# A change to a kernel

A Trainium2 kernel in raw Bass. Each change is traced through the code before it is run; then its result is given, and at the end why.

## The inputs

From the reference program:

~~~python
D_MODEL = 1024
BATCH = 1
SEQ = 256
DEPTH = 2
PLE_DIM = 256
HEAD_DIM = 128
MIX_WIDTH = D_MODEL
N_HEADS_A = MIX_WIDTH // (2 * HEAD_DIM)
A_QK_DIM = HEAD_DIM // 2
A_V_DIM = HEAD_DIM
N_HEADS_B = MIX_WIDTH // (2 * HEAD_DIM)
N_HEADS_C = MIX_WIDTH // HEAD_DIM
ROPE_THETA = 500000.0
ROPE_FRACTION = 4
QBLK = 128
DILATED_PATTERNS = ((128, 1), (512, 4), (2048, 16))
FORGET_BIAS_INIT = 2.0
RMS_EPS = 1e-6
N_EVEN = (DEPTH + 1) // 2
N_ODD = DEPTH // 2
A_QK_WIDTH = N_HEADS_A * 2 * A_QK_DIM
A_V_WIDTH = N_HEADS_A * A_V_DIM
B_WIDTH = N_HEADS_B * HEAD_DIM
EVEN_IN = 2 * A_QK_WIDTH + A_V_WIDTH + 3 * B_WIDTH + N_HEADS_B + MIX_WIDTH
ODD_IN = 4 * MIX_WIDTH
GRID_W = 64
CTX_LEN = 256
HEAD_DIM_2 = 64
A_HEADS = (D_MODEL // HEAD_DIM_2) // 2
A_KV_HEADS = 2
A_WIDTH = A_HEADS * HEAD_DIM_2
B_HEADS = (D_MODEL // HEAD_DIM_2) // 2
B_WIDTH_2 = B_HEADS * HEAD_DIM_2
DECAY_LORA = 64
ICLR_LORA = 64
GATE_LORA = 128
C_HEADS = D_MODEL // HEAD_DIM_2
C_KV_HEADS = 4
def setup_inputs(seed=0):
    out = dict(first_inputs(seed))
    for name, value in second_inputs(seed + 1).items():
        if name != "x":
            out[name + "_2"] = value
    return out
def setup_inputs(seed=0):
    import zlib
    import numpy as np
    out = dict(_drawn_inputs(seed))
    spreads = {}
    factors = {'norm_g': 4.308,
     'b_forget': 64.0,
     'qn_a': 8.0,
     'kn_a': 8.0,
     'qn_b': 8.0,
     'kn_b': 8.0,
     'lam_q1': 8.0,
     'lam_q2': 2.767,
     'subln_g': 8.0,
     'qn_c': 8.0,
     'kn_c': 8.0,
     'b_mod_2': 11.476,
     'q_gain_2': 64.0,
     'k_gain_2': 64.0,
     'rwkv_w2_2': 5.659,
     'rwkv_a0_2': 3.381,
     'rwkv_a2_2': 2.744,
     'rwkv_k_k_2': 64.0,
     'rwkv_k_a_2': 59.576,
     'rwkv_gn_w_2': 64.0,
     'rwkv_gn_b_2': 64.0,
     'sink_2': 177.449,
     'ctx_2': 5.187,
     'c_ctx_2': 5.608,
     'ffn_in_2': 4.73,
     'ffn_out_2': 4.756,
     'rwkv_r_k_2': 8.0,
     'odd_w_in_2': 8.0,
     'odd_w_out_2': 8.0}
    for name, (base, spread) in spreads.items():
        noise = np.random.default_rng([zlib.crc32(name.encode()), seed]).standard_normal(out[name].shape)
        drawn = base * np.exp(spread * noise) if base else spread * noise
        out[name] = __import__('jax').numpy.asarray(drawn.astype(out[name].dtype))
    for name, factor in factors.items():
        out[name] = (out[name] * factor).astype(out[name].dtype)
    return out
~~~

## The kernel

This version passes the check below. Parts that the changes do not touch are left out, as marked.

~~~python
from contextlib import ExitStack
import numpy as np
import concourse.bass as bass
from concourse import mybir
ALU = mybir.AluOpType
ACT = mybir.ActivationFunctionType
F32 = mybir.dt.float32
F32R = mybir.dt.float32r
I32 = mybir.dt.int32
AX_X = mybir.AxisListType.X
P = 128
D = 1024
KC = D // P
SEQ = 256
CTX = 256
TOK = SEQ + CTX
COLS = 256
# ... lines 18 to 20 left out
SPLITS = 2
LAST_SPLITS = 5
EARLY = 3
OUT_FIRST = 4
WARM = 9
PAIR_LAG = 2
AHEAD = 3
D_FF = 2816
FFC = D_FF // P
# ... lines 30 to 39 left out
class Unit:
    def __init__(self, scores, parts, outs, dst, bufs, mask=None, mask_at=0, extra=0, minus=False):
        self.scores, self.parts, self.outs, self.dst, self.bufs = scores, parts, outs, dst, bufs
        self.mask, self.mask_at, self.minus = mask, mask_at, minus
        self.width = sum(width for _, _, width, _ in scores)
        self.keys = self.width - extra
# ... lines 46 to 134 left out
    at, out = 0, {}
# ... lines 136 to 139 left out
def schedule(s):
    for layer in range(2):
# ... lines 142 to 146 left out
    s["barrier"]()
    s["norm"]("split", (0, 0), TOK)
    s["ffn"](0, 0, TOK)
    s["barrier"]()
    s["norm"]("mixed", (0, 3), TOK)
    s["blend"](0)
    s["barrier"]()
    s["recurrence"]()
    s["barrier"]()
    s["project_parts"](TOK)
    s["barrier"]()
    s["norm"]("split", (0, 6), TOK)
    s["ffn"](0, 1, TOK)
    s["barrier"]()
    s["norm"]("split", (1, 0), TOK)
    s["ffn"](1, 0, TOK)
# ... lines 163 to 169 stand in the diff
    s["ffn"](1, 1, SEQ)
    s["barrier"]()
    s["norm"]("final", 0, SEQ)
    s["store"]()
# ... lines 174 to 179 left out
        self.slot, self.taken = 0, 0
# ... lines 181 to 193 left out
    halves = [("v", tile, m, j) for j, tile in enumerate(mixer["v"]) for m in range(2)]
# ... lines 195 to 200 left out
def mixer_order(layer):
    for h in range(32):
# ... lines 203 to 207 left out
        for what, later in (("rope", 12), ("stat", 10), ("root", 11), ("square", 9)):
# ... lines 209 to 211 left out
        if h in UNIT_AFTER[layer]:
            yield "unit", UNIT_AFTER[layer].index(h)
        if h == SILU_AFTER[layer]:
            yield "silu", 0
        yield "products", h
# ... lines 217 to 230 stand in the diff
        evicted = [0, 2, 3, 4, 5, 9, 10, 11, 12]
        places = (("rope", 3), ("stat", 1), ("root", 2), ("square", 0))
        pairs = [6 + n for n in range(12)] + [18, 19, 20]
    else:
        main = [("values", 0)] + [("half", n) for n in range(10)]
# ... lines 236 to 238 left out
    for at, item in enumerate(main + [("none", 0)]):
# ... lines 240 to 245 left out
        for what, later in places:
            for i, begun in enumerate(evicted):
                if begun + later == at:
                    yield what, i
# ... lines 250 to 255 stand in the diff
def weight_order():
    order = []
# ... lines 258 to 285 left out
    names = "start norm barrier recurrence store".split()
# ... lines 287 to 291 left out
def ffn_halves(order, n):
    halves = []
    for at, (name, which, j) in enumerate(order):
# ... lines 295 to 297 left out
        elif name == "ffn_out" and which == n:
            part, j = j
            halves += [Half("out", at, m, *FF_OUT_PARTS[part], 2 * j + m) for m in range(2)]
    return halves
def blend_halves(order, layer):
    halves = []
    for name, j in BLENDS[layer]:
        at = order.index((name, 0, j))
# ... lines 306 to 309 left out
        elif name == "w_in_r":
            halves += [Half("shift", at, m, 0, KC, 2 * j + m) for m in range(2) if 2 * j + m < 15]
# ... lines 312 to 319 stand in the diff
        self.n = 0
    def next(self):
        self.n += 1
        return (self.n - 1) % BANKS, (self.n - 1) // BANKS
# ... lines 324 to 327 left out
        before = self.seen.get(name, 0)
        self.seen[name] = before + more
        return before
def build(nc, ins, out):
    order = weight_order()
    with ExitStack() as ctx:
# ... lines 334 to 336 left out
        def sem(name):
            if name not in sems:
                sems[name] = ctx.enter_context(nc.semaphore(name))
            return sems[name]
        psum = [ctx.enter_context(nc.psum_tensor(f"bank{b}", [P, 512], F32)) for b in range(BANKS)]
# ... lines 342 to 347 left out
        w_hi = sb("w_hi", [P, SPLITS, KC, P], F32R)
        w_lo = sb("w_lo", [P, SPLITS, KC, P], F32R)
# ... lines 350 to 365 left out
        lam = sb("lam", [P, 8])
# ... lines 367 to 371 left out
        def param(name, k=0, n=1):
            a, _ = par_at[name]
            return par[:, a + k:a + k + n]
# ... lines 375 to 381 left out
        parts_of_x, parts_of_w = ([P, KC, TOK], F32R), ([P, SPLITS, KC, P], F32R)
# ... lines 383 to 391 left out
        with ExitStack() as stack:
            common = phase("mix", {"const": f(two_n), "small": f(s2_n), "o": f(KC, TOK)}, stack)
            ph3 = phase("rec", {"r": f(4, TOK), "k": f(4, TOK), "v": f(4, TOK), "lora": f(3, TOK), "temps": f(8, TOK),
                                "own": f(4, 2 * TOK), "more": f(8, TOK), "bt1": f(4, TOK),
                                "vt": f(4, 512), "total": f(2, 2, 4, 4)})
            ph2 = phase("mix_in", {"before": f(15, TOK), "x_hi": parts_of_x, "x_lo": parts_of_x, "w_hi": parts_of_w, "w_lo": parts_of_w,
                                   "q": f(4, TOK), "k": f(1, TOK), "v": f(4, P), "pT": f(2, 512)})
            ph2["p"] = hn[:, 0:6, :]
            mixed = [ph2]
            for ph in (ph2, ph3):
                ph.update(common)
# ... lines 403 to 416 stand in the diff
                return [ph5[name][:, chunks, :].rearrange("p c (k m) -> p (c k) m", m=P) for name in ("h_hi", "h_lo")]
            return w_hi[:, n % SPLITS], w_lo[:, n % SPLITS]
        def last_half(n):
            s = n % LAST_SPLITS
# ... lines 421 to 426 stand in the diff
            return ring[h.tile % RING][:].rearrange("p (c k m) -> p c k m", k=2, m=COLS)[:, 0:h.nk // 2, :, h.m * P:(h.m + 1) * P]
        y_sum = hn[:, 4:8, :]
# ... lines 429 to 437 left out
        def s2(name):
            return pick(ph2["small"], s2_at, name)
        def c4(name):
            return pick(ph4["const"], win_at, name)
        def mixer_steps(layer):
            def pair(tensor, c, *how):
                return Step(tensor[:, c:c + 2, :].rearrange("p c t -> p (c t)"), SEQ, *how)
            steps = []
# ... lines 446 to 475 left out
        half_cols = [slice(0, SEQ), slice(SEQ, TOK)]
# ... lines 477 to 522 left out
        def units_of(kind):
# ... lines 524 to 556 left out
            elif kind == "gqa":
                for j in range(4):
                    for t in range(2):
                        cols = slice(t * P, (t + 1) * P)
                        for half in range(2):
                            rows = slice(64 * half, 64 * half + 64)
                            sc = [(ph2["q"][rows, j, cols], ph2["k"][rows, 0, k0:k0 + SEQ], SEQ, []) for k0 in (0, SEQ)]
                            pv = [(kt, ph2["v"][:, kt, rows]) for kt in range(4)]
                            us.append(Unit(sc, 1, [(64 * half, 64, pv)], ph2["o"][:, j, cols].unsqueeze(1), bufs=ph2))
            elif kind == "gqa_ctx":
                for g in range(2):
                    for t in range(2):
                        cols = slice(SEQ + t * P, SEQ + (t + 1) * P)
                        for half in range(2):
                            rows = slice(64 * half, 64 * half + 64)
                            sc, outs = [], []
# ... lines 573 to 576 left out
            else:
                for j in range(8):
                    for t in range(2):
                        cols = slice(t * P, (t + 1) * P)
                        for half in range(2):
                            rows = slice(64 * half, 64 * half + 64)
                            kv = 2 * (j // 4) + half
                            head = 4 * kv + j % 4
# ... lines 585 to 591 stand in the diff
        def wkv_pairs(direction):
            return [2, 3, 0, 1] if direction == 0 else [3, 2, 1, 0]
# ... lines 594 to 628 left out
        def decays(hf):
            sums = [[("sums", d, hf, n) for n in range(5 + d)] for d in range(2)]
            products = [[("decay", d, hf, n) for n in range(6)] for d in range(2)]
            return sums, products
        def readout(hf):
# ... lines 634 to 636 left out
            for g in range(2):
                yield ("normed", hf, g)
                yield ("affine", hf, g)
            for g in range(2):
# ... lines 641 to 647 stand in the diff
            out, before = list(readout(1)), len(late)
            for k, step in enumerate(wkv_order()):
                if step != ("state", 3, 1):
                    yield ("scan", *step)
# ... lines 652 to 660 left out
        def by_head(h):
            return slice(h * C, (h + 1) * C)
# ... lines 663 to 702 left out
        def _(pe):
# ... lines 704 to 711 left out
            def take_bank():
                b, use = turns.next()
                if use:
                    pe.wait_ge(bank_free[b], use)
                return psum[b], bank_full[b]
            done_tiles, last_product = [0], [0]
            def take_tile():
                n = tile_no[0]
                tile_no[0] += 1
                if done_tiles[0]:
                    b, use = last_product[0] % BANKS, last_product[0] // BANKS
                    pe.wait_ge(bank_full[b], use + 1)
                    pe.nop().then_inc(sem("tile_used"), done_tiles[0])
                    done_tiles[0] = 0
                pe.wait_ge(slot_loaded[n % RING], 16 * (n // RING + 1))
                return ring[n % RING]
            def release_tile(product=None):
                done_tiles[0] += 1
                last_product[0] = turns.n - 1 if product is None else product
# ... lines 731 to 734 left out
            def start():
                pe.wait_ge(sem("lam_products"), 1)
                bank, full = take_bank()
                pe.matmul(bank[:, 0:2], ones[0:64, :], lam[0:64, 0:2], start=True, stop=True).then_inc(full, 1)
# ... lines 739 to 749 left out
            sums, sums_base = [], [0]
# ... lines 751 to 763 left out
            def wait_normed(kc):
                pe.wait_ge(sem("normed"), tally.seen.get("normed", 0) - KC + kc + 1)
            def norm_and_count(kind, which, tok, summed=None):
# ... lines 767 to 792 stand in the diff
                if c == 0:
                    out_base[:] = [tally("w_split", KC), tally("o_split", KC)]
                h = parts_out[c]
                pe.wait_ge(sem("w_split"), out_base[0] + c + 1)
# ... lines 797 to 800 left out
            def out_part(bank, c, kc, tok):
                high, low = mixed_half(0)(c)
                if c == 0:
                    pe.wait_ge(sem("o_split"), out_base[1] + kc + 1)
                hi, lo = ph2["x_hi"][:, kc, 0:tok], ph2["x_lo"][:, kc, 0:tok]
# ... lines 806 to 809 left out
                if kc == 0 and c > 0:
                    mm.then_inc(sem("w_used"), 1)
                return pe.matmul(bank[:, 0:tok], low[:, kc, :], hi, start=False, stop=kc == KC - 1)
            out_base = []
            def project_parts(tok):
                for c, h in enumerate(parts_out):
# ... lines 816 to 822 left out
                    for kc in range(OUT_FIRST if c == 0 else 0, KC):
                        if c == KC - 1 and kc == KC - 2:
                            sum_squares(KC - 2, tok)
# ... lines 826 to 840 stand in the diff
                steps = blend_steps(layer)
                norms, scores = head_norms(steps), attention_pairs(units)
                b_r = tally("heads_roped", sum(st.rope is not None for st in steps))
# ... lines 844 to 847 left out
                def k_and_values():
                    (bank, full), (v_bank, v_full) = take_bank(), take_bank()
                    keep_busy(bank)
                    pe.wait_ge(sem("w_split"), b_w + 1)
                    tile_no[0] = halves[0].tile + 1
                    w = ring[halves[0].tile % RING]
                    high, low = mixed_half(layer)(0)
                    held["v"] = (turns.n - 1) % BANKS, (turns.n - 1) // BANKS
                    for kc in range(KC):
                        wait_normed(kc)
                        hi, lo = mixed[layer]["x_hi"][:, kc, :], mixed[layer]["x_lo"][:, kc, :]
# ... lines 859 to 870 left out
                def dense(n):
                    h = halves[n]
                    pe.wait_ge(sem("w_split"), b_w + n + 1)
# ... lines 874 to 887 left out
                            mm.then_inc(sem("w_used"), 1)
# ... lines 889 to 1144 left out
                            pe.wait_ge(sem("w_split"), b_w + n + 1)
# ... lines 1146 to 1154 left out
                            mm.then_inc(sem("w_used"), 1)
# ... lines 1156 to 1161 left out
                    pe.wait_ge(sem("w_split"), b_w + n + 1)
# ... lines 1163 to 1194 left out
                            mm.then_inc(sem("w_used"), 1)
# ... lines 1196 to 1414 left out
            schedule(dict(
                start=start, norm=norm_and_count, blend=blend, project=project, project_parts=project_parts, mixer=mixer, leave=leave,
                barrier=barrier, ffn=ffn, recurrence=recurrence, store=store))
        @block.scalar
        def _(act):
            turns, tally = Turns(), Tally()
# ... lines 1421 to 1426 left out
            def full_bank():
                b, use = turns.next()
                act.wait_ge(bank_full[b], use + 1)
                return psum[b], bank_free[b]
            def wait_read(free):
                act.wait_ge(free, (turns.n - 1) // BANKS + 1)
            def start():
# ... lines 1434 to 1437 left out
                bank, free = full_bank()
                nc.scalar.activation(lam[:, 2:4], bank[:, 0:2], ACT.Exp).then_inc(free, 1)
# ... lines 1440 to 1451 stand in the diff
            out_used = [0]
            def out_high(kc, tok):
                nc.scalar.activation(ph2["x_hi"][:, kc, 0:tok], ph2["o"][:, kc, 0:tok], ACT.Copy).then_inc(sem("o_hi_ready"), 1)
# ... lines 1455 to 1459 left out
            def project_parts(tok):
# ... lines 1461 to 1478 left out
                        act.wait_ge(bank_free[b], use + 1)
                        square(c - 1, tok)
# ... lines 1481 to 1497 stand in the diff
                    link(nc.scalar.activation(step_of[d][hf][:, m, :], rate[d][hf][:, m, :], ACT.Identity,
                                              scale=param("k_a", m), bias=less[:, m:m + 1]))
            def exps(d, hf):
# ... lines 1501 to 1506 left out
            def blend(layer):
                halves, units = parts_of[layer], blend_units(layer)
                used = tally("w_used", len(halves) - 1)
                norms, scores = head_norms(blend_steps(layer)), attention_pairs(units)
                def dense(n):
                    h = halves[n]
                    if h.kind == "shift":
# ... lines 1514 to 1516 left out
                        nc.scalar.activation(rec_chunks[h.c], bank[:, :], ACT.Copy, scale=keep[:, h.c:h.c + 1]).then_inc(sem("kept"), 1)
# ... lines 1518 to 1522 left out
                    else:
                        nc.scalar.activation(ph2[h.kind][:, h.c, :], bank[:, :], ACT.Copy).then_inc(free, 1)
                        wait_read(free)
                def values():
                    for half in range(2 if layer else 1):
                        bank, free = full_bank()
                        v = ph4["v"][:, 2 * half:2 * half + 2, :] if layer else ph2["v"][:, :, :]
                        nc.scalar.activation(v.rearrange("p t c -> p (t c)"), bank[:, :], ACT.Copy).then_inc(free, 1)
# ... lines 1531 to 1534 left out
                def lora():
# ... lines 1536 to 1538 left out
                    nc.scalar.activation(ph3["lora"][:, 0, :], ph3["lora"][:, 0, :], ACT.Tanh).then_inc(sem("lora_ready"), 1)
                    nc.scalar.activation(ph3["lora"][:, 2, :], ph3["lora"][:, 2, :], ACT.Sigmoid)
                def feature(what, *how):
# ... lines 1542 to 1549 left out
                    elif what == "exps":
                        exps(*how)
                shifted = {}
# ... lines 1553 to 1558 stand in the diff
                        values()
                    elif what == "pair":
# ... lines 1561 to 1567 left out
            def barrier():
# ... lines 1569 to 1572 left out
            def exp_and_ln():
                if table[0] != "natural_log_exp_and_others":
                    table[0] = "natural_log_exp_and_others"
                    act.preload_act_table_set(table[0])
            def other_table():
                table[0] = None
            roots, sums = [0], []
            def root_of_sums(r, tok):
                b, use = sums[-1]
                act.wait_ge(bank_full[b], use + 1)
                nc.scalar.activation(r, psum[b][:, 0:tok], ACT.Ln, scale=1.0 / D, bias=param("eps")).then_inc(sem("sums_read"), 1)
                act.wait_ge(sem("sums_read"), len(sums))
# ... lines 1585 to 1590 left out
            def square(c, tok):
                if c >= 4:
                    act.wait_ge(sem("square_taken"), taken[0] + c - 3)
                nc.scalar.activation(squares[c % 4][:, 0:tok], x[:, c, 0:tok], ACT.Square).then_inc(sem("squares"), 1)
# ... lines 1595 to 1605 stand in the diff
                act.wait_ge(slot_loaded[h.tile % RING], 16 * (h.tile // RING + 1))
                if n >= LAST_SPLITS:
                    act.wait_ge(sem("w_used"), used + n - LAST_SPLITS + 1)
                nc.scalar.activation(last_half(n)[0][:, 0:h.nk // 2], raw_last(h), ACT.Copy).then_inc(sem("w_hi_ready"), 1)
            def norm_stage(kind, which, tok, summed):
# ... lines 1611 to 1627 left out
                if kind in ("split", "mixed"):
                    layer, v = which
                    b = tally("x_scaled", KC)
                    for kc in range(KC):
# ... lines 1632 to 1639 left out
                        nc.scalar.activation(x_hi[:, kc, 0:tok], hn[:, kc, 0:tok], ACT.Copy).then_inc(sem("x_hi_ready"), 1)
# ... lines 1641 to 1656 left out
            def attention(us):
# ... lines 1658 to 1660 left out
                def step(i):
                    if i < n:
                        b, use = turns.next()
                    if 2 <= i < n + 2:
                        u = us[i - 2]
                        bank, free = full_bank()
                        nc.scalar.activation(u.bufs["pT"][:, (i - 2) % 2, 0:u.width], bank[:, 0:u.width], ACT.Copy).then_inc(sem("pT_ready"), 1)
                        act.wait_ge(sem("pT_ready"), b_t + i - 1)
                        act.nop().then_inc(free, 1)
                    if i < n:
# ... lines 1671 to 1673 left out
                        for k in range(u.parts):
                            last = nc.scalar.activation(u.bufs["p"][:, i % 3, k * w:(k + 1) * w], psum[b][:, k * w:(k + 1) * w], ACT.Exp,
                                                        bias=stats[:, i % 4, k:k + 1],
                                                        accum_out=stats[:, i % 4, 2 + k:3 + k])
                        last.then_inc(bank_free[b], 1)
                        act.wait_ge(bank_free[b], use + 1)
                        act.nop().then_inc(sem("exp_ready"), 1)
                    if i >= 3:
# ... lines 1682 to 1686 left out
                        nc.scalar.activation(u.dst, bank[p0:p0 + dv, 0:k * P].rearrange("p (k t) -> p k t", k=k),
                                             ACT.Copy).then_inc(free, 1)
                return step, came_out
            def attention_pairs(us):
                n = len(us) // 2
                b_max = tally("pair_max", 2 * n)
                lag, slots = PAIR_LAG, 2 * PAIR_LAG + 2
                def step(i):
                    taken = [turns.next() for _ in range(2)] if i < n else []
                    if i >= lag + 1:
# ... lines 1697 to 1703 stand in the diff
                            bank, free = full_bank()
                            nc.scalar.activation(u.bufs["pT"][:, e, 0:u.keys], bank[:, 0:u.keys], ACT.Copy).then_inc(free, 1)
                    for e, (b, _) in enumerate(taken):
                        u, at = us[2 * i + e], (2 * i + e) % 4
                        act.wait_ge(sem("pair_max"), b_max + 2 * i + e + 1)
                        w = u.width // u.parts
                        for k in range(u.parts):
                            last = nc.scalar.activation(u.bufs["p"][:, (2 * i + e) % slots, k * w:(k + 1) * w],
                                                        psum[b][:, k * w:(k + 1) * w], ACT.Exp, bias=stats[:, at, k:k + 1],
                                                        accum_out=stats[:, at, 2 + k:3 + k])
                        last.then_inc(bank_free[b], 1)
                return step
            def mixer(layer):
# ... lines 1717 to 1724 left out
                def dense(h):
# ... lines 1726 to 1728 left out
                    if kind == "v":
                        nc.scalar.activation(ph1["v"][:, m, c * COLS:(c + 1) * COLS], bank[:, 0:COLS], ACT.Copy).then_inc(free, 1)
                    elif kind == "heads":
                        nc.scalar.activation(ph1["q"][:, c, :], bank[:, 0:SEQ], ACT.Copy).then_inc(free, 1)
                    elif h <= SILU_AFTER[layer]:
                        nc.scalar.activation(ph1["z"][:, c, :], bank[:, 0:SEQ], ACT.Copy).then_inc(free, 1)
# ... lines 1735 to 1952 left out
        def _(dve):
# ... lines 1954 to 1960 left out
            def full_bank():
                b, use = turns.next()
                dve.wait_ge(bank_full[b], use + 1)
                return psum[b], bank_free[b]
            def wait_read(free):
                dve.wait_ge(free, (turns.n - 1) // BANKS + 1)
            def modulate(t, parts=range(4), products=ms2):
                layer, j = t // MOD_TILES, t % MOD_TILES
                for part in parts:
                    if part % 2 == 0:
                        dve.wait_ge(sem(f"mod_rows_in{part // 2}"), 16 * (t + 1))
                    if t in (0, MOD_AFTER_SCAN) and part == 0:
                        dve.wait_ge(sem("c_silu_ready"), 2 if t else 1)
                    dst = modv[:, layer].rearrange("p v k c -> p (v k) c")[:, 2 * j + part // 2, part % 2:part % 2 + 1]
                    link(V.scalar_tensor_tensor(products[:].rearrange("p a b -> p (a b)"), mod_rows[:, part // 2, :], 1.0,
                                                c_silu[:, part % 2, :], ALU.mult, ALU.mult, accum_out=dst))
                    if part % 2:
                        dve.nop().then_inc(sem("mod_rows_used"), 1)
                    if part == 3 and j % 4 == 3:
                        complete(layer, j // 4)
            def complete(layer, v):
                done = modv[:, layer, v]
                link(V.tensor_tensor(done, done, param("b_mod", 72 * layer + KC * v, KC).unsqueeze(2).broadcast_to([P, KC, 2]), ALU.add))
                if v in (1, 4, 7):
                    link(V.tensor_scalar(done, done, 1.0, None, ALU.add))
                if v in (2, 8):
                    link(V.tensor_scalar(done, done, 0.5, None, ALU.mult))
            def beside():
# ... lines 1989 to 1996 stand in the diff
                link(V.tensor_scalar(lam[:, 5:6], lam[:, 4:5], -LAM_INIT, None, ALU.add))
                for k, (name, by) in enumerate((("qn_a", 64 ** -0.5), ("qn_b", 128 ** -0.5), ("qn_c", 128 ** -0.5),
                                                ("q_gain", 64 ** -0.5), ("subln", 1.0 - LAM_INIT))):
                    link(V.tensor_scalar(gains[:, k:k + 1], param(name), by, None, ALU.mult))
# ... lines 2001 to 2003 left out
            def mean(v, tok, scale, eps_value):
                bank, free = full_bank()
                link(V.tensor_scalar(v, bank[:, 0:tok], scale, eps_value, ALU.mult, ALU.add))
                dve.nop().then_inc(free, 1)
                dve.nop().then_inc(sem("mean_ready"), 1)
            def mean_of_sums(v, tok):
                b, use = sums[-1]
                dve.wait_ge(bank_full[b], use + 1)
                dve.wait_ge(sem("sums_read"), len(sums))
                link(V.tensor_scalar(v, psum[b][:, 0:tok], 1.0 / D, EPS, ALU.mult, ALU.add))
                dve.nop().then_inc(bank_free[b], 1)
# ... lines 2015 to 2020 left out
            sums = []
            split_base = [0]
            def split_low(halves, n, place=split_half):
                h = halves[n]
                if n == 0:
                    split_base[0] = tally("w_hi_ready", len(halves))
                dve.wait_ge(sem("w_hi_ready"), split_base[0] + n + 1)
                high, low = place(n)
                V.tensor_tensor(low[:, 0:h.nk, :], raw_half(h), high[:, 0:h.nk, :].bitcast(F32),
                                ALU.subtract).then_inc(sem("w_split"), 1)
            def split_low_last(halves, n):
# ... lines 2032 to 2035 left out
                high, low = last_half(n)
                V.tensor_tensor(low[:, 0:h.nk // 2], raw_last(h), high[:, 0:h.nk // 2].bitcast(F32),
                                ALU.subtract).then_inc(sem("w_split"), 1)
            def norm(kind, which, tok, summed=None):
# ... lines 2040 to 2045 stand in the diff
                if kind == "split":
                    halves = halves_of[2 * which[0] + (which[1] > 0)]
                    split = split_low_last if which == (1, 6) else split_low
                b_hi = tally("x_hi_ready", KC) if kind in ("split", "mixed") else 0
                def low_part(kc):
                    dve.wait_ge(sem("x_hi_ready"), b_hi + kc + 1)
                    to = ph5 if kind == "split" else mixed[which[0]]
                    V.tensor_tensor(to["x_lo"][:, kc, 0:tok], hn[:, kc, 0:tok], to["x_hi"][:, kc, 0:tok].bitcast(F32),
                                    ALU.subtract).then_inc(sem("normed"), 1)
# ... lines 2055 to 2072 left out
            def shift(c):
# ... lines 2074 to 2078 left out
                link(V.scalar_tensor_tensor(d3[:, :, 1:SEQ], b3[:, :, 0:SEQ - 1], param("mu", c),
                                            d3[:, :, 1:SEQ], ALU.mult, ALU.add))
# ... lines 2081 to 2087 stand in the diff
                    gated_add(bank, free, layer, 5, c, tok)
            def out_low(kc, tok):
                dve.wait_ge(sem("o_hi_ready"), kc + 1)
                V.tensor_tensor(ph2["x_lo"][:, kc, 0:tok], ph2["o"][:, kc, 0:tok], ph2["x_hi"][:, kc, 0:tok].bitcast(F32),
                                ALU.subtract).then_inc(sem("o_split"), 1)
# ... lines 2093 to 2096 left out
            def project_parts(tok):
# ... lines 2098 to 2100 left out
                for c in range(KC):
                    if 2 <= c + 1 < KC:
                        split_low(parts_out, c + 1, mixed_half(0))
                    if c == 4:
                        sums.append(turns.next())
                    bank, free = full_bank()
                    gated_add(bank, free, 0, 5, c, tok)
# ... lines 2108 to 2114 stand in the diff
                    dve.nop().then_inc(sem("logs0"), 1)
                elif n == 4:
                    total = ph3["total"][:, 1, hf].rearrange("p m c -> p (m c)")
                    link(V.tensor_copy(total, inc1_chunks[:, :, C - 1]))
                    link(V.tensor_tensor(exc1_chunks, total.unsqueeze(2).broadcast_to([P, 16, C]), inc1_chunks, ALU.subtract))
                else:
                    link(V.tensor_tensor(inc, exc, sig[1][hf], ALU.add))
                    dve.nop().then_inc(sem("logs1"), 1)
            def decay(d, hf, n):
                cols = half_cols[hf]
# ... lines 2125 to 2140 left out
                else:
                    link(V.tensor_tensor(bt, bt, a, ALU.mult))
                    dve.nop().then_inc(sem(f"decayed{d}"), 1)
            def bonus_in(hf):
                cols = half_cols[hf]
                for m in range(4):
                    last = V.scalar_tensor_tensor(bonus_of[hf][:, m, :], ph3["r"][:, m, cols], param("r_k", m), ph3["k"][:, m, cols],
                                                  ALU.mult, ALU.mult)
                link(last)
# ... lines 2150 to 2156 stand in the diff
                    decay(*how)
                elif what == "bonus_in":
                    bonus_in(*how)
            def blend(layer):
                halves, units = parts_of[layer], blend_units(layer)
                norms, scores = head_norms(blend_steps(layer)), attention_pairs(units)
                if layer == 0:
                    link(V.tensor_tensor(keep[:], param("mu", 0, 15), param("mu", 15, 15), ALU.add))
                    link(V.tensor_scalar(keep[:], keep[:], -1.0, 1.0, ALU.mult, ALU.add))
# ... lines 2166 to 2172 stand in the diff
                            shift(halves[i].c)
                        else:
# ... lines 2175 to 2186 left out
            def gated_add(bank, free, layer, v, c, tok):
                parts = [(0, slice(0, SEQ)), (1, slice(SEQ, TOK))][:tok // SEQ]
                for k, cols in parts:
                    last = V.scalar_tensor_tensor(x[:, c, cols], bank[:, cols], modv[:, layer, v, c, k:k + 1],
                                                  x[:, c, cols], ALU.mult, ALU.add)
                last.then_inc(free, 1)
            def barrier():
# ... lines 2194 to 2196 left out
            def head_norms(steps):
                def chunks(st, t):
                    return t.rearrange("p (c t) -> p c t", t=st.tok)
                def step(what, i):
# ... lines 2201 to 2203 left out
                    elif what == "root":
                        done = sem("qk_normed" if st.rope else "heads_plain")
# ... lines 2206 to 2256 left out
            def attention_pairs(us):
                n = len(us) // 2
                lag, read, slots = PAIR_LAG, {}, 2 * PAIR_LAG + 2
                def largest(i):
                    read[i] = []
                    for e in range(2):
# ... lines 2263 to 2265 left out
                        src = bank[:, 0:u.width].rearrange("p (k w) -> p k w", k=u.parts)
                        if u.mask is not None:
                            part = src[:, :, u.mask_at:u.mask_at + u.mask.shape[2]]
                            link(V.tensor_tensor(part, part, u.mask, ALU.add))
                        V.tensor_reduce(stats[:, (2 * i + e) % 4, 0:u.parts], src, AX_X, ALU.max, negate=True).then_inc(sem("pair_max"), 1)
                def rescaled(i):
# ... lines 2272 to 2276 left out
                    for e in range(2):
                        for k in range(u.parts):
                            pk = u.bufs["p"][:, (2 * i + e) % slots, k * w:(k + 1) * w]
                            last = V.tensor_scalar(pk, pk, stats[:, at + e, 4 + k:5 + k], None, ALU.mult)
                    last.then_inc(sem("pair_ready"), 1)
                def step(i):
                    if i < n:
                        largest(i)
# ... lines 2285 to 2291 stand in the diff
                return step
            def mixer(layer):
# ... lines 2294 to 2308 left out
                def rope_tables():
                    magic = 1.5 * 2 ** 23
                    two_pi = 2 * np.pi
                    hi = float(np.float32(6.28125))
# ... lines 2313 to 2568 left out
    part = w[k0 * P:(k0 + nk) * P, j * COLS:(j + 1) * COLS]
# ... lines 2570 to 2573 left out
def _by_head(order, width=64):
# ... lines 2575 to 2589 left out
    order = weight_order()
# ... lines 2591 to 2650 left out
~~~

## The check

Each version is built for the chip and then run in the instruction-level simulator with its race detector on. The run must end, and the outputs must be finite and agree with the reference within bounds. A version can fail by a data race, a semaphore race, a deadlock, NaN or inf, wrong values, a read of memory that it has not written, or a refusal by the build. The simulator fills memory that was never written with NaN and refuses most reads of bytes that still belong to an earlier tile.

## Change 1, to the kernel above

~~~diff
--- before.py
+++ after.py
@@ -163,7 +163,6 @@
     s["barrier"]()
     s["norm"]("mixed", (1, 3), TOK)
     s["blend"](1)
-    s["barrier"]()
     s["project"]("w_out_2o", 1, SEQ)
     s["barrier"]()
     s["norm"]("split", (1, 6), SEQ)
@@ -217,14 +216,16 @@
 BLENDS = ([("w_in_a", j) for j in (2, 0, 1)] + [("w_in_r", j) for j in (6, 7, 2, 3, 0, 1, 4, 5)],
           [("w_in_w", j) for j in (5, 4, 0, 1, 2, 3)])
 FEATURES_BEFORE = {
-    9: [("lora",)], 10: [*(("rates", "w2", d, 1, g) for d in range(2) for g in range(2)), ("exp_table",)],
-    11: [("sums", 0, 1, n) for n in range(2)], 12: [("sums", 0, 1, n) for n in range(2, 4)],
+    9: [("lora",)], 10: [("rates", "w2", 1, (0, 1)), ("exp_table",)],
+    11: [("rates", "w2", 1, (2, 3)), ("exp_table",), *(("sums", 0, 1, n) for n in range(2))], 12: [("sums", 0, 1, n) for n in range(2, 4)],
     13: [("sums", 0, 1, 4), ("sums", 1, 1, 0)], 14: [("sums", 1, 1, n) for n in range(1, 3)],
-    15: [*(("rates", "a2", d, 1, g) for d in range(2) for g in range(2)), ("exp_table",), *(("sums", 1, 1, n) for n in range(3, 5))],
-    16: [("steps", 0, 1), ("sums", 1, 1, 5)], 17: [("exps", 0, 1), ("steps", 1, 1)],
+    15: [("rates", "a2", 1, (0, 1)), ("exp_table",), *(("sums", 1, 1, n) for n in range(3, 5))],
+    16: [("rates", "a2", 1, (2, 3)), ("exp_table",), ("steps", 0, 1), ("sums", 1, 1, 5)], 17: [("exps", 0, 1), ("steps", 1, 1)],
     18: [("exps", 1, 1), *(("decay", 0, 1, n) for n in range(5))],
     19: [("decay", 0, 1, 5), ("bonus_in", 1), *(("decay", 1, 1, n) for n in range(2))],
     20: [("decay", 1, 1, n) for n in range(2, 6)]}
+OUT_SPLIT_AFTER = 8, 9
+OUT_SLOTS = 4
 def blend_order(layer):
     if layer == 0:
         main = [("half", 0), ("values", 0)] + [("half", n) for n in range(1, 20)]
@@ -250,6 +251,8 @@
         for i, place in enumerate(pairs):
             if place == at:
                 yield "pair", i
+                if layer and i in OUT_SPLIT_AFTER:
+                    yield "out_weight", OUT_SPLIT_AFTER.index(i)
 class Step:
     def __init__(self, flat, tok, gain, dim, scale, rope):
         self.flat, self.tok, self.gain, self.dim, self.scale, self.rope = flat, tok, gain, dim, scale, rope
@@ -312,8 +315,8 @@
         elif j < 5:
             halves += [Half("q", at, m, 0, KC, 2 * j + m) for m in range(2)]
     return halves
-def out_halves(order):
-    at = order.index(("w_out_2e", 0, 0))
+def out_halves(order, name):
+    at = order.index((name, 0, 0))
     return [Half("out", at + c // 2, c % 2, 0, KC, c) for c in range(KC)]
 class Turns:
     def __init__(self):
@@ -403,14 +406,16 @@
         win_at, win_n = columns({n: CONST_WIDTH[n] for n in CONST_GROUPS["win"]})
         ph4 = phase("win", {"const": f(win_n), "q": f(10, TOK), "v": f(4, 256), "o": f(KC, TOK),
                             "p": f(6, 400), "pT": f(2, 384),
-                            "x_hi": parts_of_x, "x_lo": parts_of_x, "w_hi": parts_of_w, "w_lo": parts_of_w})
+                            "x_hi": parts_of_x, "x_lo": parts_of_x,
+                            "w_hi": ([P, OUT_SLOTS, KC, P], F32R), "w_lo": ([P, OUT_SLOTS, KC, P], F32R)})
         mixed.append(ph4)
+        window_out = [ph4["o"][:, :, cols].bitcast(F32R) for cols in (slice(0, SEQ), slice(SEQ, TOK))]
         ph5 = phase("ffn", {n: ([P, k, TOK], F32R) for n, k in (("x_hi", KC), ("x_lo", KC), ("h_hi", FFC), ("h_lo", FFC))})
         ffn_gate, ffn_hidden = sq2, rs2
         squares = [sq2[:, 0, :], sq2[:, 1, :], rs2[:, 0, :], rs2[:, 1, :]]
         halves_of = [ffn_halves(order, n) for n in range(4)]
         parts_of = [blend_halves(order, layer) for layer in range(2)]
-        parts_out = out_halves(order)
+        parts_out, window_halves = out_halves(order, "w_out_2e"), out_halves(order, "w_out_2o")
         def split_half(n):
             if n < EARLY:
                 chunks = slice(FFC - 2 * (EARLY - n), FFC - 2 * (EARLY - n) + 2)
@@ -421,6 +426,9 @@
             return [ph5[name][:, 4 * s:4 * s + 4, SEQ:TOK].rearrange("p c (k m) -> p c k m", m=P) for name in ("h_hi", "h_lo")]
         def mixed_half(layer):
             return lambda n: (mixed[layer]["w_hi"][:, n % SPLITS], mixed[layer]["w_lo"][:, n % SPLITS])
+        def window_half(n):
+            slot = (n + SPLITS) % OUT_SLOTS
+            return ph4["w_hi"][:, slot], ph4["w_lo"][:, slot]
         def raw_half(h):
             return ring[h.tile % RING][:].rearrange("p (k c) -> p k c", k=KC)[:, 0:h.nk, h.m * P:(h.m + 1) * P]
         def raw_last(h):
@@ -585,7 +593,7 @@
                             sc = [(ph4["q"][rows, j, cols], ph4["q"][rows, 8 + j // 4, k0:k0 + 192], 192, []) for k0 in (P, P + 192)]
                             sc.append((c4("sink_q")[0:4, cols], param("sink_k", 2 * head, 2)[0:4, :], 2, []))
                             pv = [(kt, ph4["v"][:, 1 + kt, 64 * kv:64 * kv + 64]) for kt in range(3)]
-                            us.append(Unit(sc, 1, [(64 * half, 64, pv)], ph4["o"][:, j, cols].unsqueeze(1), bufs=ph4,
+                            us.append(Unit(sc, 1, [(64 * half, 64, pv)], [part[:, j, cols].unsqueeze(1) for part in window_out], bufs=ph4,
                                            mask=mask_of(c4("window"), t, 1, P, SEQ), extra=2))
             return us
         SRC["o2w"] = ph4["o"]
@@ -641,7 +649,7 @@
                 yield ("gate", hf, g)
         def recurrence_order():
             sums, products = decays(0)
-            rates = [("rates", w, d, 0, g) for w in ("w2", "a2") for d in range(2) for g in range(2)]
+            rates = [("rates", w, 0, (m,)) for w in ("w2", "a2") for m in range(4)]
             late = [("vt", 2), ("vt", 3), ("bonus", 1), ("vt", 0), ("vt", 1), *rates, ("bonus_in", 0), *sums[0], ("bonus", 0),
                     *sums[1][0:2], ("steps", 0, 0), ("exps", 0, 0), *sums[1][2:], *products[0][0:2], ("steps", 1, 0), ("exps", 1, 0),
                     *products[0][2:], *products[1]]
@@ -767,26 +775,29 @@
                 norm(kind, which, tok, kind != "gain" if summed is None else summed)
                 tally("normed", KC)
             def project(name, layer, tok):
-                o = ph4["o"] if layer else ph2["o"]
-                for c in range(KC):
-                    m = c % 2
-                    if m == 0:
-                        w = take_tile()
+                b_w = tally("w_split", KC)
+                for c, h in enumerate(window_halves):
+                    pe.wait_ge(sem("w_split"), b_w + c + 1)
+                    tile_no[0] = h.tile + 1
+                    if h.m == 1:
+                        release_tile()
                     bank, full = take_bank()
-                    product = turns.n - 1
-                    if m == 1 and c > 1:
+                    high, low = window_half(c)
+                    if h.m == 1 and c > 1:
                         sum_squares(c - 3, tok)
                         sum_squares(c - 2, tok)
                     for kc in range(KC):
                         if c == KC - 1 and kc == KC - 2:
                             sum_squares(KC - 2, tok)
-                        mm = pe.matmul(bank[:, 0:tok], w[:, kc * COLS + m * P:kc * COLS + (m + 1) * P],
-                                       o[:, kc, 0:tok], start=kc == 0, stop=kc == KC - 1)
+                        hi, lo = (part[:, kc, :] for part in window_out)
+                        mm = pe.matmul(bank[:, 0:tok], high[:, kc, :], hi, start=kc == 0, stop=False)
                         if kc == 0:
                             first(mm)
+                        mm = pe.matmul(bank[:, 0:tok], high[:, kc, :], lo, start=False, stop=False)
+                        if kc == 0 and c > 0:
+                            mm.then_inc(sem("w_used"), 1)
+                        mm = pe.matmul(bank[:, 0:tok], low[:, kc, :], hi, start=False, stop=kc == KC - 1)
                     mm.then_inc(full, 1)
-                    if m == 1:
-                        release_tile(product)
                 sum_squares(KC - 1, tok)
             begun_out = []
             def begin_out(c):
@@ -826,15 +837,16 @@
                         mm = out_part(bank, c, kc, tok)
                     mm.then_inc(full, 1)
                 sum_squares(KC - 1, tok)
-            def rates(w, d, hf, g):
-                rows = by_head(d)
-                bank, full = take_bank()
+            def rates(w, hf, ms):
+                taken = [take_bank() for d in range(2)]
                 pe.wait_ge(sem("lora_ready"), 1)
-                for k in range(2):
-                    m = 2 * g + k
-                    mm = pe.matmul(bank[:, k * SEQ:(k + 1) * SEQ], s2(w)[rows, m * P:(m + 1) * P],
-                                   ph3["lora"][rows, int(w == "a2"), half_cols[hf]], start=True, stop=True)
-                mm.then_inc(full, 1)
+                for k, m in enumerate(ms):
+                    for d, (bank, full) in enumerate(taken):
+                        rows = by_head(d)
+                        mm = pe.matmul(bank[:, k * SEQ:(k + 1) * SEQ], s2(w)[rows, m * P:(m + 1) * P],
+                                       ph3["lora"][rows, int(w == "a2"), half_cols[hf]], start=True, stop=True)
+                        if m == ms[-1]:
+                            mm.then_inc(full, 1)
             def blend(layer):
                 halves, units = parts_of[layer], blend_units(layer)
                 b_w = tally("w_split", len(halves))
@@ -1440,12 +1452,19 @@
                 other_table()
                 act.wait_ge(sem("c_in"), 16)
                 nc.scalar.activation(c_silu[:], c_silu[:], ACT.Silu).then_inc(sem("c_silu_ready"), 1)
+            window_used = [0]
+            def window_weight(n):
+                if n == 0:
+                    window_used[0] = tally("w_used", KC - 1)
+                split_high(window_halves, n, window_used[0], window_half, 0, OUT_SLOTS)
             def project(name, layer, tok):
+                window_weight(2)
+                window_weight(3)
                 for c in range(KC):
+                    if 4 <= c + 3 < KC:
+                        window_weight(c + 3)
                     if c == 4:
                         sums.append(turns.next())
-                    if c == KC - 2:
-                        exp_and_ln()
                     b, use = turns.next()
                     act.wait_ge(bank_free[b], use + 1)
                     square(c, tok)
@@ -1481,17 +1500,17 @@
                 b, use = came[KC - 1]
                 act.wait_ge(bank_free[b], use + 1)
                 square(KC - 1, tok)
-            def rates(w, d, hf, g):
+            def rates(w, hf, ms):
                 other_table()
-                bank, free = full_bank()
                 to, bias = (sig, "w0") if w == "w2" else (rate, "a0")
-                for k in range(2):
-                    m = 2 * g + k
-                    last = nc.scalar.activation(to[d][hf][:, m, :], bank[:, k * SEQ:(k + 1) * SEQ], ACT.Sigmoid, bias=param(bias, 4 * d + m))
-                last.then_inc(free, 1)
-                wait_read(free)
-                if w == "w2":
-                    act.nop().then_inc(sem("sigmoids"), 2)
+                for d in range(2):
+                    bank, free = full_bank()
+                    for k, m in enumerate(ms):
+                        last = nc.scalar.activation(to[d][hf][:, m, :], bank[:, k * SEQ:(k + 1) * SEQ], ACT.Sigmoid, bias=param(bias, 4 * d + m))
+                    last.then_inc(free, 1)
+                    wait_read(free)
+                    if w == "w2":
+                        act.nop().then_inc(sem(f"sigmoids{d}"), len(ms))
             def steps_of(d, hf):
                 act.wait_ge(sem(f"logs{d}"), 2 - hf)
                 for m in range(4):
@@ -1553,6 +1572,8 @@
                 for what, i in blend_order(layer):
                     if what == "half":
                         dense(i)
+                    elif what == "out_weight":
+                        window_weight(i)
                     elif what == "next":
                         split_high(halves, i, used, mixed_half(layer), 0)
                     elif what == "values":
@@ -1595,11 +1616,11 @@
                 if c == KC - 1:
                     taken[0] += 4
             taken = [0]
-            def split_high(halves, n, used, place=split_half, private=EARLY):
+            def split_high(halves, n, used, place=split_half, private=EARLY, slots=SPLITS):
                 h = halves[n]
                 act.wait_ge(slot_loaded[h.tile % RING], 16 * (h.tile // RING + 1))
-                if n >= SPLITS + private:
-                    act.wait_ge(sem("w_used"), used + n - SPLITS + 1)
+                if n >= slots + private:
+                    act.wait_ge(sem("w_used"), used + n - slots + 1)
                 nc.scalar.activation(place(n)[0][:, 0:h.nk, :], raw_half(h), ACT.Copy).then_inc(sem("w_hi_ready"), 1)
             def split_high_last(halves, n, used):
                 h = halves[n]
@@ -1697,7 +1718,10 @@
                         u = us[2 * (i - lag - 1)]
                         bank, free = full_bank()
                         k = len(u.outs)
-                        nc.scalar.activation(u.dst, bank[:, 0:k * P].rearrange("p (k t) -> p k t", k=k), ACT.Copy).then_inc(free, 1)
+                        src, dst, done = bank[:, 0:k * P].rearrange("p (k t) -> p k t", k=k), u.dst, free
+                        if u.bufs is ph4:
+                            dst, done = u.dst[0], sem("high_out")
+                        nc.scalar.activation(dst, src, ACT.Copy).then_inc(done, 1)
                     if lag <= i < n + lag:
                         for e in range(2):
                             u = us[2 * (i - lag) + e]
@@ -1989,8 +2013,6 @@
                 if (t := side.take()) is not None:
                     modulate(t)
             def start():
-                lv = param("lam", 0, 4).rearrange("p (a b) -> p a b", b=2)
-                V.tensor_tensor(lam[:, 0:2], lv[:, :, 0], lv[:, :, 1], ALU.mult).then_inc(sem("lam_products"), 1)
                 b, use = turns.next()
                 dve.wait_ge(bank_free[b], use + 1)
                 link(V.tensor_tensor(lam[:, 4:5], lam[:, 3:4], lam[:, 2:3], ALU.subtract))
@@ -2040,6 +2062,8 @@
                 summed = kind != "gain" if summed is None else summed
                 if not summed:
                     dve.wait_ge(sem("params_in"), 16)
+                    lv = param("lam", 0, 4).rearrange("p (a b) -> p a b", b=2)
+                    V.tensor_tensor(lam[:, 0:2], lv[:, :, 0], lv[:, :, 1], ALU.mult).then_inc(sem("lam_products"), 1)
                     sums.append(turns.next())
                 mean_of_sums(ms2[:, 0, 0:tok], tok)
                 refine(rstd[:, 0:tok], ms2[:, 0, 0:tok])
@@ -2081,7 +2105,11 @@
                 V.scalar_tensor_tensor(d3[:, :, 0:SEQ - 1], b3[:, :, 1:SEQ], param("mu", 15 + c),
                                        d3[:, :, 0:SEQ - 1], ALU.mult, ALU.add).then_inc(free, 1)
             def project(name, layer, tok):
+                split_low(window_halves, 2, window_half)
+                split_low(window_halves, 3, window_half)
                 for c in range(KC):
+                    if 4 <= c + 3 < KC:
+                        split_low(window_halves, c + 3, window_half)
                     if c == 4:
                         sums.append(turns.next())
                     bank, free = full_bank()
@@ -2108,7 +2136,7 @@
             def summed_logs(d, hf, n):
                 inc, exc = (homes[0]["rt"][hf], homes[0]["kt"][hf]) if d == 0 else (inc1, exc1)
                 if n < 4:
-                    dve.wait_ge(sem("sigmoids"), 8 * (1 - hf) + 4 * d + n + 1)
+                    dve.wait_ge(sem(f"sigmoids{d}"), 4 * (1 - hf) + n + 1)
                     link(V.tensor_tensor_scan(inc[:, n, :], c2("reset")[:, 0:SEQ], sig[d][hf][:, n, :], 0.0, ALU.mult, ALU.add))
                 elif d == 0:
                     link(V.tensor_tensor(exc, inc, sig[0][hf], ALU.subtract))
@@ -2150,7 +2178,8 @@
                 dve.nop().then_inc(sem("bonus_in"), 1)
             def feature(what, *how):
                 if what == "rates":
-                    turns.next()
+                    for d in range(2):
+                        turns.next()
                 elif what == "sums":
                     summed_logs(*how)
                 elif what == "decay":
@@ -2166,7 +2195,9 @@
                     link(V.tensor_scalar(less[:], param("k_a", 0, 4), -1.0, 1.0, ALU.mult, ALU.add))
                     dve.nop().then_inc(sem("keep_ready"), 1)
                 for what, i in blend_order(layer):
-                    if what == "next":
+                    if what == "out_weight":
+                        split_low(window_halves, i, window_half)
+                    elif what == "next":
                         split_low(halves, i, mixed_half(layer))
                     elif what == "half":
                         if halves[i].kind == "shift":
@@ -2285,7 +2316,14 @@
                     if 1 <= i < n + 1:
                         rescaled(i - 1)
                     if i >= lag + 1:
-                        turns.next()
+                        u = us[2 * (i - lag - 1)]
+                        if u.bufs is ph4:
+                            bank, free = full_bank()
+                            dve.wait_ge(sem("high_out"), i - lag)
+                            src = bank[:, 0:P].unsqueeze(1)
+                            V.tensor_tensor(u.dst[1], src, u.dst[0].bitcast(F32), ALU.subtract).then_inc(free, 1)
+                        else:
+                            turns.next()
                     if lag <= i < n + lag:
                         for e in range(2):
                             turns.next()
~~~

### Trace

1. The diff in order.
   - `schedule`: drops the barrier between `blend(1)` and `project`.
   - `FEATURES_BEFORE`, `recurrence_order`, `rates`: a call now takes two banks, one per direction. Semaphore `sigmoids` becomes `sigmoids0` and `sigmoids1`.
   - `blend_order`: yields `out_weight` 0 and 1 after pairs 8 and 9.
   - `out_halves` takes a name. `window_halves` is new.
   - `ph4`: `w_hi`/`w_lo` go from 2 to 4 slots. `window_out` views `ph4["o"]` as high (columns 0:256) and low (256:512) in F32R.
   - Window `Unit`: its destination is now a list of two views.
   - TensorE `project`: three matmuls per chunk, with waits on `w_split`.
   - ScalarE `project`, `window_weight`, `split_high`: a slot count; `exp_and_ln` goes.
   - ScalarE `attention_pairs`: the high copy increments `high_out`. VectorE writes the low part and increments `bank_free`.
   - `lam_products` moves from VectorE `start` to the unsummed `norm`.

2. `rates`. Do the turns agree? TensorE takes two banks per call, ScalarE calls `full_bank` once per `d`, and VectorE's `feature` skips two. For `ms=(0,1)` bank d receives columns 0:256 and 256:512, and `full` rises on m=1. For `ms=(m,)` only columns 0:256 are written, and only those are read. The two directions use different row tiles but different banks, which meets the rule in the Trainium skill's "PSUM — Partial Sum Buffer" that different row tiles must not access the same bank at the same time. Closed on the printed lines; the recurrence's own loop is left out.

3. `sigmoids{d}`. Half 1 runs first. `("rates","w2",1,(0,1))` adds 2 to each semaphore and (2,3) adds 2 more, giving 4. `summed_logs(d,1,n)` waits for `n+1`: n=0 wants 1, n=3 wants 4. In the recurrence, hf=0 adds 1 per m, and the wait is `4+n+1`, so n=3 wants 8. The counts close.

4. Weight slots. `(n+2) % 4` maps halves 0, 1, 2, 3, 4 to slots 2, 3, 0, 1, 2. Blend uses slots 0 and 1, so halves 0 and 1 may be split during the pairs. Half 4 reuses slot 2 and waits for `w_used` at `used+4-4+1`, so one increment, attached to the high-times-low matmul at c=1, kc=0. TensorE matmuls complete in program order, so all of c=0 is finished by then. Half 7 wants 4, which c=4 supplies, the last reader of its slot being c=3. Seven increments match the tally of KC−1. Closed, provided that blend's own `next` items end before pair 8; the lines with that order are left out.

5. Does `split_low` wait correctly? n=0 takes a fresh `w_hi_ready` base and half n waits for base+n+1. ScalarE issues halves 0 and 1 in blend, 2 and 3 at the start of `project`, then c+3 from c=1: 4 to 7. VectorE has the same order. It closes.

6. `lam_products`. TensorE `start` waits for 1, now supplied in the unsummed `norm` after `params_in`. Whether that norm precedes `start` in the schedule lies in left-out lines. A first norm ahead of it satisfies the wait; no fault can be charged to the printed lines.

7. Space. Each slot is 8·128·4 = 4096 bytes; two more slots in each of two tensors add 16 KiB to the `win` phase. The phase total cannot be formed from the printed lines.

8. The high and low outputs. At step i ScalarE copies pair i−3 to `u.dst[0]` and increments `high_out`. VectorE waits for `i - lag`: step 3 wants 1, step 18 wants 16. It then subtracts the high part, one PSUM input and one SBUF input, into `u.dst[1]`, and its completion increments `bank_free`. ScalarE and VectorE are therefore ordered on that bank, and the bank is released once. Two halves of 64 rows form one 128-row copy. This handover between the two engines closes.

9. Who tells TensorE that `window_out` is complete? Formerly blend's end and `project` were separated by the deleted barrier. The new `project` at c=0 has `pe.wait_ge(sem("w_split"), b_w + c + 1)`, then `take_bank`, then matmuls on `part[:, kc, :]` for kc 0 to 7. There is no wait on `high_out`, and no semaphore is named for the low part except `bank_free`.
   - `w_split` at b_w+1 comes from half 0, split on VectorE after pair item 8. It says nothing of later pairs.

10. Could `take_bank` order it by chance? There are 32 units, so 16 pairs, with lag 2. Let T be the turn of c=0, with blend's last turns directly before it. Step 18 takes out15 at T−1. Step 17 takes out14 at T−4 and the two transposes of pair 15 at T−3, T−2. Step 16 takes out13 at T−7 and the transposes of pair 14 at T−6, T−5. The transposes of pair 13 stand at T−9, T−8.
   - With eight banks (2 MiB of PSUM, 2 KiB banks, and the Trainium skill's PSUM page gives eight per partition), c=0 waits for turn T−8, a transpose bank of pair 13. c=1 waits for out13, c=4 for out14 and c=7 for out15.
   - c=0 reads kc=7, columns 0:256. Pair index is 2j+t, so pair 14 fills chunk 7, columns 0:128, and pair 15 fills columns 128:256. Both the high copy (ScalarE) and the low subtraction (VectorE) of pair 15 are unordered with it.

11. Does TensorE's own program order help? Pair 15's value product must precede c=0 on TensorE, and ScalarE's copy waits on that product's `bank_full`. That orders the product before the copy, the opposite of what is needed: nothing makes c=0's matmul follow the copy. The Trainium skill's "Trainium Architecture — The Big Picture" states that engines synchronise only through semaphores. About 21 matmuls lie between, so in time the data may often be there, but that is no ordering.
   - Could `first(mm)` supply it? It acts on the matmul after its creation at kc=0, and its definition is left out; none of the printed lines connects it with `high_out`. The TensorE attention steps in blend are left out too, and the low half's only signal is the out bank's `bank_free`, whose wait is reached at c=7.

12. ScalarE's removed `exp_and_ln` only drops a table preload; blend's last activations are Exp and Copy. No fault shows there.

13. Forecast. The surest fault is step 10's: c=0 of `project` reads chunk 7 of `window_out` while ScalarE and VectorE may still be writing pair 15, with the barrier gone and no replacement wait printed. Counts, slots and banks elsewhere balance, so no hang is forecast. The detector is expected to report a data race between the TensorE read and the write to `ph4["o"]`. What remains doubtful is an unseen wait at blend's end and the space total.

Verdict before the run: it fails with a data race (chance of passing: 17 in 100).

### Result

The version failed with a data race.

~~~text
RaceCondition: Single-core race (core 0)
READ(win_o) without proper synchronization with prior op WRITE(win_o) which is DVE instruction #1875, but this READ is only synchronized with DVE instructions through #1874.
Prior Instruction I-24978 : DVE TensorTensor wait:S[high_out]>=14 out=[dt.float32r@win_o_set+3456:[[4096, 128], [1, 128]]] in=[dt.float32@bank7_set:[[512, 128], [1, 128]], dt.float32@win_o_set+3200:[[4096, 128], [1, 128]]] op=AluOpType.subtract  update:S[bank_free7]++1
Current Instruction I-14619 :  PE Matmult out=[dt.float32@bank6_set:[[512, 128], [1, 256]]] in=[dt.float32r@win_o_set+3328:[[4096, 128], [1, 256]], dt.float32r@win_w_hi_set+2816:[[4096, 128], [1, 128]]] start_tensor_calc=False stop_tensor_calc=False tile_size=(128, 128) tile_position=(0, 0) 
~~~

## Trying a fix

Steps 9 and 10 found it: I-14619 (bank6) is c=0's `lo` product at kc=6, I-24978 (bank7) pair 13's low write, turn T−7. TensorE must also wait for `bank_free` of turns T−7, T−4 and T−1; `high_out` alone would leave the low half unordered.

~~~diff
--- before.py
+++ after.py
@@ -777,4 +777,5 @@
             def project(name, layer, tok):
                 b_w = tally("w_split", KC)
+                blended = turns.n
                 for c, h in enumerate(window_halves):
                     pe.wait_ge(sem("w_split"), b_w + c + 1)
@@ -790,4 +791,7 @@
                         if c == KC - 1 and kc == KC - 2:
                             sum_squares(KC - 2, tok)
+                        if c == 0 and kc >= KC - 2:
+                            for back in ((7,) if kc == KC - 2 else (4, 1)):
+                                pe.wait_ge(bank_free[(blended - back) % BANKS], (blended - back) // BANKS + 1)
                         hi, lo = (part[:, kc, :] for part in window_out)
                         mm = pe.matmul(bank[:, 0:tok], high[:, kc, :], hi, start=kc == 0, stop=False)
~~~

Each `bank_free` increment follows the low subtraction, which follows `high_out`, so both halves of chunks 6 and 7 precede their first reads. Turn T−10 is already covered by the take at T−2. No count or space changes, and the awaited writes do not depend on `project`, so no deadlock is expected. Turn distances rest on left-out blend code, though bank7 against bank6 agrees with seven turns; a hidden second fault is the main risk. Chance of passing: 78 in 100.

The patched version passed the check.

The run confirms that the added waits close the reported race and that none other shows; the patched version was not run on a chip. The patch cures the fault and keeps the barrier deleted. The cause's "must also wait" is too strong: VectorE's queue is FIFO, so T−1 alone before kc=6 would do. The turn distances rest partly on left-out blend lines.

## Why change 1 failed

A reader on one engine needs a wait that can pass only after the last writes of the other engines to what it reads. Half 0's `w_split` counts a split made before the late pairs' outputs, and the bank that c=0 takes waits for turn T−8, which ScalarE frees by copying a transpose of pair 13 before it copies outputs 13 to 15.

Before the change, the `s["barrier"]()` between `blend` and `project` protected these reads.

A chip would be exposed as well, by the rule on semaphores that step 11 cites. Not run there.

The trace in hindsight. Steps 9 and 10 decided it: no wait on the outputs, and out13 at T−7 awaited only at c=1.

Step 10, "c=4 for out14 and c=7 for out15", is false: `if c == 4: sums.append(turns.next())` takes turn T+4, so out14 is met by the sums bank and out15 at c=6. Step 11's "reached at c=7" repeats this. Its "only signal" is false too: `split_low(window_halves, 2, window_half)` follows every low write of blend in VectorE's queue, and the wait on `w_split` at c=2 counts it, so only the reads of c=0 and c=1 are exposed.

Steps 10 and 13 name chunk 7 and pair 15; the reported pair is 13, in chunk 6, read earlier at kc=6.

Steps 2, 4, 6, 7 and 11 leaned on left-out lines. The patched version, which adds only waits on TensorE, settles the `lam_products`, space and `rates` doubts for the simulator.

To carry over. When a barrier between producer and consumer phases is removed, check that before each read the consumer has waited for something ordered after every engine's last write to the bytes it reads. A wait on a weight or on a free PSUM bank serves only where the increment it counts comes after those writes.
